# A change to a kernel

A Trainium2 kernel in raw Bass. Each change is traced through the code before it is run; then its result is given, and at the end why.

## The inputs

From the reference program:

~~~python
D_MODEL = 1024
BATCH = 1
SEQ = 2048
DEPTH = 1
DEC_BATCH = 8
DEC_SEQ = 8
PAST_LEN = 4096
PAGE_SIZE = 128
SSM_WIDTH = D_MODEL // 2
SSM_GROUP = 16
N_SSM_GROUPS = SSM_WIDTH // SSM_GROUP
SSM_STATE = 64
ATTN_WIDTH = D_MODEL - SSM_WIDTH
HEAD_DIM = 64
N_HEADS = ATTN_WIDTH // HEAD_DIM
N_KV_HEADS = 2
GQA = N_HEADS // N_KV_HEADS
KV_WIDTH = N_KV_HEADS * HEAD_DIM
IN_WIDTH = SSM_WIDTH + ATTN_WIDTH + 2 * KV_WIDTH
WINDOW = 128
BLOCK = 128
NUM_BUCKETS = 32
MAX_DISTANCE = 128
N_EXPERT_GROUPS = 4
EXPERTS_PER_GROUP = 4
N_EXPERTS = N_EXPERT_GROUPS * EXPERTS_PER_GROUP
TOP_K = 2
D_EXPERT = 256
N_MOD = 6
EPS = 1e-6
NEG_INF = -1e30
kernel_name = "hymba_s5_swa_sink_hmoe_decode_step"
~~~

The reference program's inputs, by name, type and shape:

~~~text
x_prompt: float32 [1, 2048, 1024]
x_sample: float32 [8, 8, 1024]
cache_k: float32 [1, 8, 128, 2, 64]
cache_v: float32 [1, 8, 128, 2, 64]
state_ssm_re: float32 [1, 8, 32, 64]
state_ssm_im: float32 [1, 8, 32, 64]
c_prompt: float32 [1, 1024]
c_sample: float32 [8, 1024]
rel_bias_table: float32 [32, 8]
w_ada: float32 [1, 1024, 6144]
b_ada: float32 [1, 6144]
g_pre_mix: float32 [1, 1024]
g_post_mix: float32 [1, 1024]
g_pre_ffn: float32 [1, 1024]
g_post_ffn: float32 [1, 1024]
w_in: float32 [1, 1024, 1280]
ssm_lam_re: float32 [1, 32, 64]
ssm_lam_im: float32 [1, 32, 64]
ssm_log_dt: float32 [1, 32]
ssm_b_re: float32 [1, 32, 64, 16]
ssm_b_im: float32 [1, 32, 64, 16]
ssm_c_re: float32 [1, 32, 16, 64]
ssm_c_im: float32 [1, 32, 16, 64]
ssm_d: float32 [1, 512]
w_glu: float32 [1, 512, 512]
b_glu: float32 [1, 512]
attn_sinks: float32 [1, 8]
g_ssm_out: float32 [1, 512]
g_attn_out: float32 [1, 512]
w_out: float32 [1, 1024, 1024]
w_group_router: float32 [1, 1024, 4]
b_group_router: float32 [1, 4]
w_expert_router: float32 [1, 1024, 4, 4]
b_expert_router: float32 [1, 4, 4]
w_exp_gate: float32 [1, 16, 1024, 256]
w_exp_up: float32 [1, 16, 1024, 256]
w_exp_down: float32 [1, 16, 256, 1024]
~~~

## The kernel

This version passes the check below. Parts that the changes do not touch are left out, as marked.

~~~python
import math
from contextlib import ExitStack
import numpy as np
import concourse.bass as bass
from concourse import mybir
F32 = mybir.dt.float32
F32R = mybir.dt.float32r
BF16 = mybir.dt.bfloat16
I32 = mybir.dt.int32
U32 = mybir.dt.uint32
ALU = mybir.AluOpType
ACT = mybir.ActivationFunctionType
AX = mybir.AxisListType
P = 128
D = 1024
KD = D // P
SEQ = 2048
DB, DT = 8, 8
NS = DB * DT
NPT = SEQ // P
NT = NPT + 1
TOK = NT * P
SW = 512
AW = 512
KVW = 128
INW = SW + AW + 2 * KVW
HD = 64
NG, GC, NST = 32, 16, 64
L = 8
NCH = SEQ // L
WIN = 128
NBUCKET = 32
NH, NKV, GQ = 8, 2, 4
NE, EPG, NEG_ = 16, 4, 4
DE = 256
EPS = 1e-6
MASKED = -1e30
class Semaphores:
    def __init__(self, nc):
        self.nc, self.held = nc, []
    def __enter__(self):
        return self
    def get(self, name):
        self.held.append(self.nc.alloc_semaphore(name=name))
# ... lines 45 to 52 left out
    def __init__(self, nc, top, tag):
        self.nc, self.top, self.tag, self.stack = nc, top, tag, ExitStack()
# ... lines 55 to 58 left out
    def sb(self, name, shape, dt=F32):
        return self.stack.enter_context(self.nc.sbuf_tensor(f"{self.tag}_{name}", shape, dt))
    def ps(self, name, shape, dt=F32):
        return self.stack.enter_context(self.nc.psum_tensor(f"{self.tag}_{name}", shape, dt))
    def sem(self, name):
        return self.top.get(f"{self.tag}_{name}")
    def block(self):
        return self.stack.enter_context(self.nc.Block())
class Routing:
    def place(self, nc, area, at):
        self.area, self.at = area, at
        own = lambda name, a, shape: nc.alloc_sbuf_tensor_at(f"route_{name}", shape, F32, offset=at + a * D * 4)
        self.wgu, self.wd, self.o = own("wgu", 0, [P, 12 * D]), own("wd", 12, [P, 6 * D]), own("o", 18, [P, 2, D])
    def fence(self, s):
        s.sb("below", [P, (self.at + s.nc.sbuf_base // -32 * 32) // 4])
        s.sb("area", [P, 2 * (2 + KD), D])
        assert s.nc.sbuf_base == self.at + 2 * (2 + KD) * D * 4
    def constants(self, s):
        self.first_gu = [s.sem(f"first_gu{e}") for e in range(NSL)]
        self.x2_stored, self.hn_stored = s.sem("x2_stored"), s.sem("hn_stored")
        self.rc, self.before = (s.stack.enter_context(s.nc.sbuf_tensor(f"route_{n}", [P, w], F32, side="right")) for n, w in (("rc", RCW), ("before", P)))
# ... lines 80 to 85 left out
class Steps:
    def __init__(self, eng, sem):
        self.eng, self.sem, self.base, self.n = eng, sem, 0, 0
# ... lines 89 to 96 left out
    nc.tensor.matmul(out, hi, w_hi, start=first, stop=False)
    nc.tensor.matmul(out, hi, w_lo, start=False, stop=False)
    return nc.tensor.matmul(out, lo, w_hi, start=False, stop=final)
def mod_row(T, row, r=0, n=P):
# ... lines 101 to 105 left out
REC = {}
_at = 0
for _n, _w in (("N", 192), ("M0", 16), ("M", 128), ("T", 128), ("MS", 128), ("COS", NCH), ("SIN", NCH), ("H0", DB)):
    REC[_n] = (_at, _w)
    _at += _w
RECW = _at + (-_at) % 8
# ... lines 112 to 119 left out
SR = NS + 32
NCK = NG // 2
# ... lines 122 to 128 stand in the diff
        proj = io
        x = s.sb("x", [P, 2, D])
        hl = s.sb("hl", [P, 2, 2, KD * P], F32R)
        hi, lo = (hl[:, :, n, :].rearrange("p b (k n) -> p b k n", k=KD) for n in range(2))
# ... lines 133 to 138 stand in the diff
        Ea, ES = E[:, 0:2048].rearrange("p (r g m) -> p r g m", r=2, m=16), E[:, 2048:].rearrange("p (r g m) -> p r g m", r=2, m=16)
# ... lines 140 to 145 left out
        cc_in = modP[:, 0, :].rearrange("p (r n h q) -> p r n h q", r=2, n=4, h=2)
# ... lines 147 to 153 stand in the diff
        NB, kq = s.sb("NB", [P, 2, 2, L, GC]), s.sb("kq", [GC, 2, 2, P])
# ... lines 155 to 167 stand in the diff
        (c_loaded, cleared, consts, c_ready, cT_done, cT_ready, mod_mm, mod_done, folded, params, bc_in, flipped) = (
# ... lines 169 to 171 left out
        unit_in = [s.sem(f"unit{n}") for n in range(4)]
# ... lines 173 to 179 stand in the diff
        reduced, sins, step, pstep, e_ready, singles = (s.sem(n) for n in ("reduced", "sins", "step", "pstep", "e_ready", "singles"))
        tt_zero, mats, n_out, kq_mm, kq_a, kq_v, tab_v, tab_p, small_out = (
            s.sem(n) for n in ("tt_zero", "mats", "n_out", "kq_mm", "kq_a", "kq_v", "tab_v", "tab_p", "small_out"))
        kq_moved = [s.sem("kq_moved0"), s.sem("kq_moved1")]
        kq_pool = [s.sem("kq_pool0"), s.sem("kq_pool1")]
        rec_out = [s.sem(f"rec_out{n}") for n in range(3)]
        blk = s.block()
        cols = ((0, 512), (512, 512), (1024, 256))
        xp = T["x_prompt"].rearrange("a (n p) d -> p (a n) d", p=P)
        xs = T["x_sample"].rearrange("b t d -> (b t) d")
        pv = T["proj"].rearrange("(n p) d -> p n d", p=P)
# ... lines 191 to 196 left out
        def R(b, name):
            a, n = REC[name]
            return rec[:, b, :, a:a + n]
# ... lines 200 to 204 left out
        def _(sp):
            def unit(u):
                if u >= 4:
# ... lines 208 to 215 stand in the diff
                    sp.wait_ge(rec_out[c % 3], c // 3 * 16)
                for j in range(0, L, 2):
# ... lines 218 to 257 left out
            for t in range(NPT):
                if t:
                    store(t - 1)
                if t == 3:
                    sp.wait_ge(tt_zero, 1)
                    sp.wait_ge(singles, 1)
                    sp.dma_start(T["r8"], V("rr", 2)[:, 1, :]).then_inc(small_out, 16)
# ... lines 265 to 273 stand in the diff
            for b in range(3):
                sp.wait_ge(rec_out[b], (NCK - b + 2) // 3 * 16)
        @blk.gpsimd
        def _(pool):
# ... lines 278 to 284 left out
            for h in range(2):
                at = 64 + 32 * h
# ... lines 287 to 302 left out
            for c in range(NCK):
# ... lines 304 to 306 left out
                wide = [P, 2, L, GC]
# ... lines 308 to 312 left out
                nc.gpsimd.tensor_tensor(R(b, "MS").rearrange("p g (t c) -> p g t c", t=L), a, d, ALU.subtract).then_inc(tab_p, 1)
                pool.wait_ge(tab_p, c * 2 + 1)
                wide = [P, 2, 16, 16]
# ... lines 316 to 318 left out
                nc.gpsimd.tensor_tensor(R(b, "SIN").rearrange("p g (a b) -> p g a b", a=16), a, d, ALU.add).then_inc(tab_p, 1)
# ... lines 320 to 324 left out
        def _(act):
            A = nc.scalar.activation
            def square(n):
                act.wait_ge(x_in[n % 2], n // 2 * 16 + 16)
                R = slice(0, NS) if n == 1 else slice(0, P)
# ... lines 330 to 332 left out
            def root(n):
                R = slice(0, NS) if n == 1 else slice(0, P)
# ... lines 335 to 407 left out
            for t in range(1, NPT):
# ... lines 409 to 415 left out
                for c in chunks_at(t - 1):
# ... lines 417 to 422 stand in the diff
                pe.wait_ge(unit_in[u % 4], u // 4 * 16 + 16)
                for a in range(4):
                    last = nc.tensor.matmul(mod_bank[32 * a:32 * a + 32, :], cT[:, u, :], w_bufs[:, u % 4, a * 512:(a + 1) * 512],
# ... lines 426 to 760 left out
                vec.tensor_tensor(R(b, "COS").rearrange("p g (a b) -> p g a b", a=16), x_, y_, ALU.subtract).then_inc(tab_v, 1)
# ... lines 762 to 808 left out
BW = 3 * WIN
RB = NH * BW
def bucket_onehot():
    out = np.zeros((NBUCKET + 1, BW), np.float32)
    half = NBUCKET // 2
    for m in range(BW):
        d = 2 * WIN - 1 - m
        if 0 <= d <= WIN:
            log = math.log(max(d, 1) / half) / math.log(WIN / half)
            out[d if d < half else min(half + int(log * (NBUCKET - half)), NBUCKET - 1), m] = 1.0
# ... lines 819 to 841 stand in the diff
    def spread(self, nc, pe, g):
        n = g - self.FIRST
        if n == 0:
            pe.wait_ge(self.widened, 1)
        if 1 <= n <= 2 * NH:
# ... lines 847 to 853 stand in the diff
            nc.scalar.activation(self.rows[:, h, c], self.bank[:, NCH + DB:NCH + DB + BW // 2], ACT.Copy).then_inc(self.moved, 1)
def bias_view(T, rows, head, keys):
    flat = T["bias_rows"].rearrange("p m -> (p m)")[P - 1:P - 1 + rows * (RB - 1)]
    return flat.rearrange("(q m) -> q m", m=RB - 1)[:, head * BW:head * BW + keys]
# ... lines 858 to 864 stand in the diff
        pv = T["proj"][:, SW:].rearrange("(n p) d -> p n d", p=P)
        sp.dma_start(self.sink[:, :], T["attn_sinks"][0, :].partition_broadcast(P)).then_inc(self.arrived, 16)
        sp.dma_start(self.qk[:, :, :], pv[:, 0:2, 0:AW + KVW]).then_inc(self.arrived, 16)
# ... lines 868 to 876 left out
    def finish(self, sp):
        sp.wait_ge(self.arrived, (2 + NH) * 16)
        sp.wait_ge(self.kv_stored, 4 * 16)
class ScanResults:
# ... lines 881 to 887 stand in the diff
        c = slice(b * SW // 4, (b + 1) * SW // 4)
        yp = T["y"][0:SEQ, :].rearrange("(i p j) c -> p i j c", i=2, j=L)
# ... lines 890 to 896 left out
    def store_rest(self, sp, T):
# ... lines 898 to 901 left out
        for r, part in enumerate(("re", "im")):
            c = slice(r * NST, (r + 1) * NST)
            sp.dma_start(T[f"o_ssm_{part}_prompt"][0, 0], self.fin[:, c]).then_inc(self.stored, 16)
            for n in range(2):
                dst = T[f"o_ssm_{part}_sample"].rearrange("a b g p -> (a b g) p")[n * P:(n + 1) * P, :]
                sp.dma_start(dst, self.fins[:, n, c]).then_inc(self.stored, 16)
# ... lines 908 to 932 stand in the diff
        last_ready, edges, fin_mm, fin_out, cT_out = (s.sem(n) for n in ("last_ready", "edges", "fin_mm", "fin_out", "cT_out"))
# ... lines 934 to 959 stand in the diff
                k, half = n % KD, n // KD
                width = 1024 if half else 2048
                sp.dma_start(w[:, n % 2, 0:width], T["w_ada"][0, k * P:(k + 1) * P, (half + 1) * 2048:(half + 1) * 2048 + width]).then_inc(w_in[n % 2], 16)
# ... lines 963 to 997 stand in the diff
                    first.load_tiles(sp, T)
# ... lines 999 to 1003 left out
        def _(act):
            C = nc.scalar.activation
            def gather(g):
                q = g % U5
# ... lines 1008 to 1023 stand in the diff
                    act.wait_ge(y_flipped, g - 1)
                C(yT[:, g % 2, :], ps_v[:, 0:NCH + DB], ACT.Copy).then_inc(yT_ready, 1)
                bias.move(nc, g)
            def spread(g):
# ... lines 1028 to 1034 stand in the diff
            for g in range(NG):
# ... lines 1036 to 1039 left out
                out(g)
# ... lines 1041 to 1047 stand in the diff
                if g:
                    pe.wait_ge(uT_ready, g)
                for i in range(2):
                    nc.tensor.transpose(ps_u[:, i, :], ug[:, q, i, :], ident[:, :])
                nc.tensor.transpose(ps_u[:, 2, 0:DB], ug[0:DB, q, 2, :], ident[0:DB, 0:DB]).then_inc(flipped, 1)
# ... lines 1053 to 1075 stand in the diff
                    pe.wait_ge(y_out, g)
                for i in range(2):
                    nc.tensor.transpose(ps_y[:, i * P:(i + 1) * P], yT[:, g % 2, i * P:(i + 1) * P], ident[:, :])
# ... lines 1079 to 1085 stand in the diff
                    last = nc.tensor.transpose(ps_s[:, 0, (n + 1) * P:(n + 2) * P], ss[:, 4 * n:4 * n + 4, :].rearrange("q b g -> q (b g)"), ident[:, :])
# ... lines 1087 to 1111 left out
        def _(pool):
# ... lines 1113 to 1123 left out
            for g in range(NG):
                par = g % 2
                pool.wait_ge(g_ready, g + 1)
                if g == 0:
# ... lines 1128 to 1134 stand in the diff
        def _(dve):
# ... lines 1136 to 1143 stand in the diff
                if g >= U5:
# ... lines 1145 to 1155 stand in the diff
                vec.tensor_tensor(w1[:, par, :], ps_s[:, par, 0:NCH], cos, ALU.mult).then_inc(turned, 1)
                vec.tensor_tensor(w2[:, par, :], ps_w[:, par, 0:NCH], sin, ALU.mult).then_inc(turned, 1)
# ... lines 1158 to 1175 left out
            for g in range(NG):
# ... lines 1177 to 1181 left out
                if g == 17:
                    modulation(0)
                    vec.tensor_tensor(mod[0:64, 0, :], mod[0:64, 0, :], gains[0:64, 0, :], ALU.mult).then_inc(folded, 1)
# ... lines 1185 to 1190 stand in the diff
            vec.tensor_copy(fins[:, :, :], ps_s[:, 0, P:3 * P].rearrange("p (n q) -> p n q", n=2)).then_inc(fin_out, 1)
# ... lines 1192 to 1194 left out
RG = 32
class MixingWeights:
    def __init__(self, held, plan):
        sb = held.sb
        self.w_rt, self.b_rt = sb("w_rt", [P, KD, RG]), sb("b_rt", [P, NR])
        self.b_glu, self.g_s, self.g_a = sb("b_glu", [P, SW]), sb("g_s", [P, SW]), sb("g_a", [P, AW])
        self.mod = sb("mod", [P, 2, 3, D])
        at = -(-held.nc.sbuf_base // 32) * 32
        area = sb("area", [P, 2 * (2 + KD), D], F32R)
        plan.place(held.nc, area, at)
        self.hi, self.lo = area[:, 0:2 + KD, :], area[:, 2 + KD:, :]
        self.glu_hi, self.glu_lo = (a[:, 0:2, :].rearrange("p a (b n) -> p (a b) n", b=2) for a in (self.hi, self.lo))
        self.out_hi, self.out_lo = (a[:, 2:, :] for a in (self.hi, self.lo))
        self.raw = None
        self.even, self.odd, self.rounded, self.rest, self.rows_in, self.smods, self.padded = (
            held.sem(n) for n in ("even", "odd", "rounded", "rest", "rows_in", "smods", "padded"))
    def keep(self, held):
        sb = held.sb
        self.y, self.at, self.z2 = sb("y", [P, 2, SW]), sb("at", [P, 2, AW]), sb("z2", [P, 2, SW])
    def load(self, sp, T):
        by_row = lambda a: a.rearrange("a (k p) n -> p (a k) n", p=P)
        for dst, name in ((self.b_glu, "b_glu"), (self.g_s, "g_ssm_out"), (self.g_a, "g_attn_out")):
            sp.dma_start(dst[:, :], T[name][0, :].partition_broadcast(P)).then_inc(self.rows_in, 16)
        for r in range(3):
            sp.dma_start(self.mod[:, 0, r, :], mod_row(T, 2 + r)).then_inc(self.rows_in, 16)
        sp.dma_start(self.w_rt[:, :, 0:NEG_], by_row(T["w_group_router"])).then_inc(self.rows_in, 16)
        sp.dma_start(self.w_rt[:, :, NEG_:NR], T["w_expert_router"].rearrange("a (k p) g e -> p (a k) (g e)", p=P)).then_inc(self.rows_in, 16)
        sp.dma_start(self.b_rt[:, 0:NEG_], T["b_group_router"][0, :].partition_broadcast(P)).then_inc(self.rows_in, 16)
        sp.dma_start(self.b_rt[:, NEG_:], T["b_expert_router"].rearrange("a g e -> (a g e)").partition_broadcast(P)).then_inc(self.rows_in, 16)
# ... lines 1224 to 1256 left out
    def __init__(self, s):
        sb = s.sb
        self.raw, self.qkv = sb("raw", [P, 2, D]), sb("s_qkv", [P, AW + 2 * KVW])
        self.kc, self.vc, self.vn = sb("s_kc", [P, DB, KVW]), sb("s_vc", [P, DB, KVW]), sb("s_vn", [DT, DB, KVW])
        self.kT = sb("s_kT", [P, DB, WIN + DT])
        self.width = 2 * D + AW + 2 * KVW + 3 * DB * KVW + DB * (WIN + DT)
# ... lines 1263 to 1267 left out
        ident, bias, sink, qk = first.ident, first.bias, first.sink, first.qk
# ... lines 1269 to 1282 left out
        ps_s, ps_q, ps_t, ps_o = s.ps("ps_s", [P, 4, 512]), s.ps("ps_q", [P, 512]), s.ps("ps_t", [P, 2, 512]), s.ps("ps_o", [P, 512])
# ... lines 1284 to 1293 left out
        pv = T["proj"][:, SW:].rearrange("(n p) d -> p n d", p=P)
# ... lines 1295 to 1300 left out
            def load(t):
                sp.wait_ge(k_flipped, PLACE[t - 2] + 1)
                sp.dma_start(qk[:, t % 2, :], pv[:, t, 0:AW + KVW]).then_inc(tile_in[t % 2], 16)
            def store(p):
                sp.wait_ge(o_out, p + 1)
                if ORDER[p] == "S":
                    sp.dma_start(T["attn_s"], s_o).then_inc(s_stored, 16)
                else:
                    t = ORDER[p]
                    sp.dma_start(av[:, t, :], o[:, t % 2, :]).then_inc(tile_out[t % 2], 16)
# ... lines 1311 to 1648 left out
def mixing(nc, T, top, m, lg, plan, ident):
    with Stage(nc, top, "mx") as s:
        w_rt, b_glu, g_s, g_a, mod = m.w_rt, m.b_glu, m.g_s, m.g_a, m.mod
        y, at, x = m.y, m.at, s.sb("x", [P, 2, D])
# ... lines 1653 to 1666 left out
        S = {n: s.sem(n) for n in names}
# ... lines 1668 to 1671 left out
            def __init__(self, i, k):
                self.t, self.par, self.q = i * 2 + k, k % 2, i + k // 2
                self.last = isinstance(i, int) and self.t == LAST
            def sem(self, name):
                return S[f"{name}_{'odd' if self.par else 'even'}"]
        def run(eng, step, pairs=HALF - 1):
# ... lines 1678 to 1712 left out
            def store(u):
                sp.wait_ge(S["hn_ready"], u.t + 1)
                sp.dma_start(x2v[:, bass.ds(u.t, 1), :], x[:, u.par, :].unsqueeze(1)).then_inc(u.sem("stx"), 16)
                sp.dma_start(hnv[:, bass.ds(u.t, 1), :], hn[:, u.par, :].unsqueeze(1)).then_inc(u.sem("sth"), 16)
# ... lines 1717 to 1777 left out
# ... lines 1778 to 1793 stand in the diff
# ... lines 1794 to 1804 left out
            def parts(u):
# ... lines 1806 to 1811 left out
            def step(before2, before, tile, after, after2):
                if before:
# ... lines 1814 to 1827 stand in the diff
                    round_z(after2)
# ... lines 1829 to 1847 left out
            A(hnT[:, 0:4, :], ps_t[:, 0, :].rearrange("p (k n) -> p k n", k=4), ACT.Copy).then_inc(S["n_moved_a"], 1)
            parts(Tile(0, LAST))
# ... lines 1850 to 1860 stand in the diff
                dve.wait_ge(S["z_hi"], u.t + 1)
                vec.tensor_tensor(lo, ps_z[:, :].rearrange("p (k n) -> p k n", k=4), hi.bitcast(F32), ALU.subtract).then_inc(S["z_moved"], 1)
            def move_h(u):
                for h in range(2):
                    part = slice(4 * h, 4 * h + 4)
# ... lines 1866 to 1874 stand in the diff
                dve.wait_ge(S["r34"], u.t + 1)
                vec.scalar_tensor_tensor(hc[:, u.par, 0:SW], o4[:, :], st[:, u.par, 6:7], g_s[:, :], ALU.mult, ALU.mult)
# ... lines 1877 to 1903 left out
            def logits(u):
                dve.wait_ge(S["folded"], u.t + 1)
                vec.tensor_tensor(lg[:, bass.ds(u.t, 1), :], ps_g[:, P:P + NR].unsqueeze(1), m.b_rt[:, :].unsqueeze(1), ALU.add).then_inc(S["lg_used"], 1)
            def step(before2, before, tile, after, after2):
# ... lines 1908 to 1922 stand in the diff
                    move_z(after2)
                if after:
# ... lines 1925 to 1927 left out
            first = Tile(0, 0)
# ... lines 1929 to 1949 left out
        def _(pe):
# ... lines 1951 to 1961 left out
            def glu(u, routed=None, meanwhile=None, hi=zT[:, :, :], lo=z_lo[:, :, :]):
                pe.wait_ge(S["z_moved"], u.t + 1)
                pe.wait_ge(S["glu_used"], u.t + 1)
                if routed:
                    pe.wait_ge(S["part_moved"], routed.t + 1)
                for k in range(4):
                    if meanwhile and k == 1:
                        flip_z(meanwhile)
                    last = three_products(nc, ps_g[:, :], hi[:, k, :], lo[:, k, :], m.glu_hi[:, k, :], m.glu_lo[:, k, :], k == 0, k == 3)
                last.then_inc(S["glu_done"], 1)
# ... lines 1972 to 2033 left out
NTILE = (PAIRS + NE * (P - 1)) // P
# ... lines 2035 to 2044 left out
RC = {}
# ... lines 2046 to 2052 left out
    parts = {"iota": np.tile(np.arange(P), (P, 1)), "tile": np.tile(np.arange(NT), (P, 2)), "order": np.tile([8, 4, 2, 1], (P, 1)),
             "keep": np.tile((np.arange(NT) > 0).astype(int), (P, NE)), "q": q[:, None] + 1, "nowhere": q[:, None] + TOK + 1, "place": np.arange(NTILE) * P + q[:, None], "tau": np.tile(np.arange(NTILE), (P, 1))}
# ... lines 2055 to 2060 left out
def moe(nc, T, top, lg, plan_in):
    E16 = [P, NT, NE]
    with Stage(nc, top, "ex") as s:
        rc, before = plan_in.rc, plan_in.before
# ... lines 2065 to 2072 left out
        A = s.sb("A", E16, BF16)
# ... lines 2074 to 2077 left out
        rowf, none, rows, to = s.sb("rowf", [P, NTILE]), s.sb("none", [P, NTILE]), s.sb("rows", [P, NTILE], U32), s.sb("to", [P, NTILE], U32)
        eq2, wt2, wt = s.sb("eq2", [P, 2]), s.sb("wt2", [P, 2]), s.sb("wt", [P, U])
        et, plan = s.sb("et", [1, 3, NTILE]), s.sb("plan", [1, 3, NTILE], I32)
        ident, ones16 = s.sb("ident", [P, P]), s.sb("ones16", [P, NE])
# ... lines 2082 to 2107 left out
        junk = wd[:, 3 * D:4 * D]
        names = ("x2_in G2_in G2_samples eps_set warm tailed hit tiled tiled_late numbered tail_out weighed wt_ready to_ready summed rooted rstd gained gain_moved y_pool g_ready y_ready y_out cleared5 consts5 w5_in mm5 mod5 row5 out5 ident_in step de exped hot counted planned matched turned rows_ready x_flipped x_moved_a x_moved_v w_rounded w_split d_rounded d_split a_split gu_done th_ready "
                 "sg_ready a_ready a_flipped a_moved d_done o_out_a st_even st_odd").split()
        S = {n: s.sem(n) for n in names}
        ps_r, ps_c, ps_i = ps_o[:, 0:NT * NE], ps_o[:, 512:512 + NT * NE], ps_a[:, 0:2 * NTILE]
        C = {n: rc[:, a:a + w] for n, (a, w) in RC.items()}
# ... lines 2114 to 2130 left out
        sem = lambda name, par: S[f"{name}_{'odd' if par else 'even'}"]
# ... lines 2132 to 2236 left out
                chain.then(nc.gpsimd.tensor_scalar(eq2[:, :], x[:, n, D + 2:], C["place"][:, t:t + 1], None, ALU.is_equal))
# ... lines 2238 to 2241 left out
            def store(t):
                pool.wait_ge(S["o_out_a"], t * 2 + 4)
                if t:
                    pool.wait_ge(sem("st", (t - 1) % 2), ((t - 1) // 2 + 2) * 16)
                pool.indirect_dma_start(T["acc"], bass.IndirectOffsetOnAxis(to[:, t:t + 1], 0), o[:, t % 2, :], None, compute_op=ALU.add).then_inc(sem("st", t % 2), 16)
# ... lines 2247 to 2411 left out
            vec.tensor_tensor(A[:, :, :], OH[:, 0, :, :], OH[:, 1, :, :], ALU.add).then_inc(S["hot"], 1)
# ... lines 2413 to 2546 left out
        def _(pe):
# ... lines 2548 to 2571 left out
            def gate_up(t, n):
                pe.wait_ge(S["x_moved_v"], t * 2 + 2)
                pe.wait_ge(S["w_split"], (t + NSL + 1) * PARTS)
                for k in range(KD):
                    at = slice(k * 2 * DE, (k + 1) * 2 * DE)
# ... lines 2577 to 2583 left out
            def down(t):
# ... lines 2585 to 2587 left out
                for c in range(2):
                    at = slice(c * 512, (c + 1) * 512)
# ... lines 2590 to 2626 left out
def hybrid_layer(nc, T):
    for name, (shape, dt) in SCRATCH.items():
        T[name] = nc.dram_tensor(f"scratch_{name}", shape, dt).ap()
    early = Semaphores(nc)
    with Semaphores(nc) as top, Stage(nc, None, "kept") as kept, Stage(nc, top, "route") as route:
# ... lines 2632 to 2641 stand in the diff
# ... lines 2642 to 2662 left out
    arrays, T = {}, {}
# ... lines 2664 to 2666 left out
        T[name] = nc.dram_tensor(f"in_{name}_dram", a.shape, mybir.dt.from_np(a.dtype), kind="ExternalInput").ap()
    for name, shape in OUTS:
# ... lines 2669 to 2672 left out
~~~

## The check

Each version is built for the chip and then run in the instruction-level simulator with its race detector on. The run must end, and the outputs must be finite and agree with the reference within bounds. A version can fail by a data race, a semaphore race, a deadlock, NaN or inf, wrong values, a read of memory that it has not written, or a refusal by the build. The simulator fills memory that was never written with NaN and refuses most reads of bytes that still belong to an earlier tile.

## Change 1, to the kernel above

~~~diff
--- before.py
+++ after.py
@@ -122,7 +122,7 @@
 def chunks_at(t):
     until = lambda n: min(NCK, max(0, 4 * (n - 2) // 3))
     return range(until(t - 1), until(t))
-def front(nc, T, top, cT):
+def front(nc, T, top, cT, ident, ahead):
     with Stage(nc, top, "fr") as s:
         whi, wlo = s.sb("whi", [P, KD, INW], F32R), s.sb("wlo", [P, KD, INW], F32R)
         io = s.sb("io", [P, 2, INW])
@@ -133,6 +133,7 @@
         w = s.sb("w", [P, 8192])
         w_bufs = w[:, :].rearrange("p (b n) -> p b n", b=4)
         rec = w[:, 0:6 * RECW].rearrange("p (b g w) -> p b g w", b=3, g=2)
+        at_E = -(-nc.sbuf_base // 32) * 32
         E = s.sb("E", [P, 3 * 1024])
         raw = [io[:, 0, :], io[:, 1, :], E[:, 0:INW], E[:, INW:2 * INW]] + [w_bufs[:, n, 0:INW] for n in range(4)]
         t3, t4 = w[:, 6 * RECW:6 * RECW + 512], w[:, 6 * RECW + 512:6 * RECW + 1024]
@@ -147,7 +148,7 @@
         h_in = modP[:, 1, 0:512].rearrange("p (n x r q) -> p n x r q", n=2, x=2, r=2)
         lam_in = modP[0:NG, 1, 512:768].rearrange("p (r h q) -> p r h q", r=2, h=2)
         d_in = modP[0:NG, 1, 768:768 + GC]
-        ident, junk = s.sb("ident", [P, P]), s.sb("junk", [P, D], BF16)
+        junk = s.sb("junk", [P, D], BF16)
         st = s.sb("st", [P, 4, 4])
         t1, t2 = s.sb("t1", [P, 512]), s.sb("t2", [P, 512])
         modB, gain = t1, t2
@@ -155,13 +156,16 @@
         sgn = s.sb("sgn", [P, 1])
         v = s.sb("v", [P, 40, NG])
         vi = s.sb("vi", [P, 2, NG], I32)
+        at_B = -(-nc.sbuf_base // 32) * 32
         Bm, Cm, Bb = s.sb("Bm", [P, 2, NG, GC]), s.sb("Cm", [P, 2, NG, GC]), s.sb("Bb", [P, 2, NG, GC])
         pw = s.sb("pw", [P, 2, L + 1, NG])
         PP, QQ = s.sb("PP", [P, L + 1, NG]), s.sb("QQ", [P, L + 1, NG])
         PS, QS = s.sb("PS", [P, L + 1, NG]), s.sb("QS", [P, L + 1, NG])
         PR, QR = s.sb("PR", [P, L, NG]), s.sb("QR", [P, L, NG])
         h0, hpre = s.sb("h0", [P, 2, DB, NG]), Bm[:, 0, 0:2 * DB, :].rearrange("p (b h) c -> p b (h c)", h=2)
+        room = nc.sbuf_base
         d_c = s.sb("d_c", [GC, NG])
+        assert at_B <= ahead.place(nc, s, at_E, room)
         ps_t, ps_m, ps_x = s.ps("ps_t", [P, 2, 512]), s.ps("ps_m", [P, 3, 512]), s.ps("ps_x", [P, 3, 512])
         ps_n, ps_k = (ps_x[:, 1:3, n * 256:(n + 1) * 256].rearrange("p b (g n) -> p b g n", g=2) for n in (0, 1))
         mod_bank = ps_x[:, 0, :]
@@ -173,7 +177,7 @@
         w_in = [s.sem(f"w_in{n}") for n in range(KD)]
         rounded, rest = s.sem("rounded"), s.sem("rest")
         x_in = [s.sem("x_even"), s.sem("x_odd")]
-        stored = [s.sem("st_even"), s.sem("st_odd")]
+        stored, last_u = [s.sem("st_even"), s.sem("st_odd")], s.sem("last_u")
         squared, meaned, rooted, rstd_ready = (s.sem(n) for n in ("squared", "meaned", "rooted", "rstd"))
         hn_ready, t_done, moved_a, moved_v = s.sem("hn_ready"), s.sem("t_done"), s.sem("moved_a"), s.sem("moved_v")
         mm_done, out_a, out_v = s.sem("mm_done"), s.sem("out_a"), s.sem("out_v")
@@ -208,8 +212,11 @@
                     sp.wait_ge(mod_mm, u - 3)
                 sp.dma_start(w_bufs[:, u % 4, :], T["w_ada"][0, u * P:(u + 1) * P, 0:2048]).then_inc(unit_in[u % 4], 16)
             def store(t):
-                sp.wait_ge(out_v, t + 3 if t == NPT - 1 else t + 1)
+                sp.wait_ge(out_v, t + 1)
                 sp.dma_start(pv[:, t, :], proj[:, (t + 1) % 2, :]).then_inc(stored[(t + 1) % 2], 16)
+            def store_last(t, c, parts, done):
+                sp.wait_ge(out_v, t + parts)
+                sp.dma_start(pv[:, t, c], proj[:, (t + 1) % 2, c]).then_inc(done, 16)
             def spread(c):
                 sp.wait_ge(kq_v, c * 2 + 2)
                 if c >= 3:
@@ -265,9 +272,12 @@
                     sp.dma_start(T["hpre"], hpre.rearrange("q b g -> q (b g)")).then_inc(small_out, 16)
                 for c in chunks_at(t - 1):
                     spread(c)
+                if t == NPT - 1:
+                    store_last(t, slice(0, SW), 1, last_u)
                 for c in chunks_at(t - 1):
                     store_rec(c)
-            store(NPT - 1)
+            store_last(NPT - 1, slice(SW, INW), 3, stored[0])
+            sp.wait_ge(last_u, 16)
             sp.wait_ge(stored[0], 8 * 16)
             sp.wait_ge(stored[1], 8 * 16)
             sp.wait_ge(small_out, 32)
@@ -417,6 +427,19 @@
                     tables(c)
                 if t < NPT - 1:
                     out(t)
+            act.wait_ge(tab_v, NCK * 2)
+            act.wait_ge(tab_p, NCK * 2)
+            act.wait_ge(n_out, NCK * 3)
+            act.wait_ge(small_out, 32)
+            ahead.load_first_rows(act, T)
+            for c in range(2):
+                act.wait_ge(rec_out[c], 16)
+            ahead.load_records(act, T)
+            for par in range(2):
+                act.wait_ge(stored[par], NT // 2 * 16)
+            ahead.load_later_rows(act, T)
+            act.wait_ge(last_u, 16)
+            ahead.load_last_rows(act, T)
         @blk.tensor
         def _(pe):
             def unit(u):
@@ -819,23 +842,59 @@
         else:
             out[NBUCKET, m] = 1.0
     return out
+RS = 5
+class ScanAhead:
+    def place(self, nc, s, at_u, room):
+        at_rec = (room - (RS * RECW + NG) * 4) // 32 * 32
+        here = lambda n, shape, at: nc.alloc_sbuf_tensor_at(f"ahead_{n}", shape, F32, offset=at)
+        self.at_u, self.at_rec = at_u, at_rec
+        self.u, self.us = here("u", [P, 2, L, P], at_u), here("us", [DB, L, P], at_u + 2 * L * P * 4)
+        self.rec, self.r8 = here("rec", [P, RS, RECW], at_rec), here("r8", [P, NG], at_rec + RS * RECW * 4)
+        self.u_in, self.us_in, self.r8_in = s.sem("ahead_u"), s.sem("ahead_us"), s.sem("ahead_r8")
+        self.rec_in = [s.sem(f"ahead_rec{n}") for n in range(RS)]
+        return at_rec
+    def fence(self, s):
+        base = -(-s.nc.sbuf_base // 32) * 32
+        assert base <= self.at_u, (base, self.at_u)
+        s.sb("ahead", [P, (self.at_u - base) // 4 + 3 * L * P])
+    def load_rows(self, eng, T, i, p):
+        up = T["proj"][0:SEQ, 0:P].rearrange("(i p j) c -> p i j c", i=2, j=L)
+        eng.dma_start(self.u[p, i, :, :], up[p, i, :, :]).then_inc(self.u_in, 16)
+    def load_first_rows(self, eng, T):
+        self.load_rows(eng, T, 0, slice(0, P))
+        eng.dma_start(self.us[:, :, :], T["proj"][SEQ:SEQ + NS, 0:P].rearrange("(b j) c -> b j c", j=L)).then_inc(self.us_in, 16)
+        eng.dma_start(self.r8[:, :], T["r8"]).then_inc(self.r8_in, 16)
+    def load_records(self, eng, T):
+        for g in range(4):
+            eng.dma_start(self.rec[:, g, :], T["rec"][g]).then_inc(self.rec_in[g], 16)
+    def load_later_rows(self, eng, T):
+        self.load_rows(eng, T, 1, slice(0, P - P // L))
+    def load_last_rows(self, eng, T):
+        self.load_rows(eng, T, 1, slice(P - P // L, P))
 class AttentionBias:
     FIRST = 2
-    def __init__(self, s, bank):
-        self.tab, self.wide, self.hot = s.sb("tab", [NBUCKET + 1, NH]), s.sb("wide", [NBUCKET + 1, NH, P]), s.sb("hot", [NBUCKET + 1, BW])
+    def __init__(self, s):
+        self.tab, self.hot = s.sb("tab", [NBUCKET + 1, NH]), s.sb("hot", [NBUCKET + 1, BW], F32R)
+    def place(self, s, bank):
+        self.hi, self.lo = s.sb("wide_hi", [NBUCKET + 1, NH, P], F32R), s.sb("wide_lo", [NBUCKET + 1, NH, P], F32R)
         self.rows, self.bank = s.sb("rows", [P, NH, BW]), bank
-        self.loaded, self.masked, self.widened, self.moved = (s.sem(n) for n in ("tab_loaded", "masked", "widened", "bias_moved"))
+        self.loaded, self.masked, self.rounded, self.widened, self.moved = (s.sem(n) for n in ("tab_loaded", "masked", "wide_rounded", "widened", "bias_moved"))
     def load(self, sp, T):
         sp.dma_start(self.tab[0:NBUCKET, :], T["rel_bias_table"]).then_inc(self.loaded, 16)
-        sp.dma_start(self.hot[:, :], T["onehot"]).then_inc(self.loaded, 16)
+        sp.dma_start(self.rows[0:NBUCKET + 1, 0, :], T["onehot"]).then_inc(self.loaded, 16)
     def store(self, sp, T, stored):
         sp.wait_ge(self.moved, 2 * NH)
         sp.dma_start(T["bias_rows"], self.rows[:, :, :].rearrange("p h m -> p (h m)")).then_inc(stored, 16)
+    def mask(self, nc):
+        nc.vector.memset(self.tab[NBUCKET:NBUCKET + 1, :], MASKED).then_inc(self.masked, 1)
     def widen(self, nc, dve):
-        nc.vector.memset(self.tab[NBUCKET:NBUCKET + 1, :], MASKED).then_inc(self.masked, 1)
         dve.wait_ge(self.loaded, 32)
         dve.wait_ge(self.masked, 1)
-        nc.vector.tensor_copy(self.wide[:, :, :], self.tab[:, :].unsqueeze(2).broadcast_to([NBUCKET + 1, NH, P])).then_inc(self.widened, 1)
+        tab = self.tab[:, :].unsqueeze(2).broadcast_to([NBUCKET + 1, NH, P])
+        nc.vector.tensor_copy(self.hot[:, :], self.rows[0:NBUCKET + 1, 0, :])
+        nc.vector.tensor_scalar(self.hi[:, :, :], tab, 1.0, None, ALU.mult).then_inc(self.rounded, 1)
+        dve.wait_ge(self.rounded, 1)
+        nc.vector.scalar_tensor_tensor(self.lo[:, :, :], tab, 1.0, self.hi[:, :, :].bitcast(F32), ALU.mult, ALU.subtract).then_inc(self.widened, 1)
     def part(self, g):
         n = g - self.FIRST
         return (n // 2, slice(n % 2 * BW // 2, (n % 2 + 1) * BW // 2)) if 0 <= n < 2 * NH else None
@@ -847,7 +906,9 @@
             pe.wait_ge(self.moved, n)
         if self.part(g):
             h, c = self.part(g)
-            nc.tensor.matmul(self.bank[:, NCH + DB:NCH + DB + BW // 2], self.wide[:, h, :], self.hot[:, c], start=True, stop=True)
+            at = slice(NCH + DB, NCH + DB + BW // 2)
+            nc.tensor.matmul(self.bank[:, at], self.hi[:, h, :], self.hot[:, c], start=True, stop=False)
+            nc.tensor.matmul(self.bank[:, at], self.lo[:, h, :], self.hot[:, c], start=False, stop=True)
     def move(self, nc, g):
         if self.part(g):
             h, c = self.part(g)
@@ -858,7 +919,7 @@
 class AttentionFirst:
     def __init__(self, held):
         sb = held.sb
-        self.ident, self.sink, self.bias = sb("ident", [P, P]), sb("sink", [P, NH]), sb("bias", [P, NH, 2 * WIN])
+        self.sink, self.bias = sb("sink", [P, NH]), sb("bias", [P, NH, 2 * WIN])
         self.qk = sb("qk", [P, 2, AW + KVW])
         self.arrived, self.kv_stored, self.scan_stored = held.sem("first"), held.sem("kv_stored"), held.sem("scan_stored")
     def load_tiles(self, sp, T):
@@ -881,7 +942,7 @@
     def __init__(self, s, stored):
         sb = s.sb
         self.fin, self.fins, self.mod = sb("fin", [NG, P]), sb("fins", [P, 2, P]), sb("mod", [P, 2, 512])
-        self.u, self.us = sb("u", [P, 2, L, SW]), sb("us", [DB, L, SW])
+        self.u, self.us = sb("u", [P, 2, L, SW - P]), sb("us", [DB, L, SW - P])
         self.y, self.ys = sb("y", [P, 2, L, SW]), sb("ys", [DB, L, SW])
         self.stored = stored
     def store_y(self, sp, T, b):
@@ -908,25 +969,26 @@
     def all_stored(self, eng):
         eng.wait_ge(self.stored, 23 * 16)
 U5 = 4
-def s5(nc, T, top, cT, first, proj_stored):
+def s5(nc, T, top, cT, first, proj_stored, ahead):
     with Stage(nc, top, "s5") as s:
         ident, swap = first.ident, s.sb("swap", [P, P])
         res = first.results = ScanResults(s, first.scan_stored)
         u, us, y, ys, fin, fins, mod = res.u, res.us, res.y, res.ys, res.fin, res.fins, res.mod
-        rec = s.sb("rec", [P, U5, RECW])
+        rec, r8 = ahead.rec, ahead.r8
         ug = s.sb("ug", [P, U5, 3, P])
         uT, yT = s.sb("uT", [P, U5, NCH + DB]), s.sb("yT", [P, 2, NCH + DB])
         w1, w2, G = s.sb("w1", [P, 2, NCH]), s.sb("w2", [P, 2, NCH]), s.sb("G", [P, 2, NCH])
         A, B = s.sb("A", [P, 2, NCH + DB]), s.sb("B", [P, 2, NCH])
-        r8 = s.sb("r8", [P, NG])
         lastA, lastB, ss = s.sb("lastA", [P, NG]), s.sb("lastB", [P, NG]), s.sb("ss", [P, DB, NG])
         hp = s.sb("hp", [P, DB, NG])
-        w, gains = s.sb("w", [P, 2, 2048]), s.sb("gains", [P, 2, 512])
+        w, bias = s.sb("w", [P, 2, 2048]), AttentionBias(s)
+        ahead.fence(s)
+        gains = s.sb("gains", [P, 2, 512])
         ps_u, ps_s, ps_w = s.ps("ps_u", [P, 3, P]), s.ps("ps_s", [P, 2, 512]), s.ps("ps_w", [P, 2, 512])
         ps_v, ps_y, ps_f = s.ps("ps_v", [P, 512]), s.ps("ps_y", [P, 512]), s.ps("ps_f", [P, 512])
-        loaded, tail_in, bias_out = s.sem("loaded"), s.sem("tail_in"), s.sem("bias_out")
-        rec_in = [s.sem(f"rec{q}") for q in range(U5)]
-        u_first, u_rest = s.sem("u_first"), s.sem("u_rest")
+        tail_in, bias_out = s.sem("tail_in"), s.sem("bias_out")
+        rec_in = ahead.rec_in
+        u_in = s.sem("u_in")
         ug_ready, flipped, uT_ready = s.sem("ug_ready"), s.sem("flipped"), s.sem("uT_ready")
         states, y_done, yT_ready, y_flipped, y_out = (s.sem(n) for n in ("states", "y_done", "yT_ready", "y_flipped", "y_out"))
         turned, added, g_ready, a_ready, b_ready, h_ready = (s.sem(n) for n in ("turned", "added", "g_ready", "a_ready", "b_ready", "h_ready"))
@@ -934,26 +996,31 @@
         edges0, lastb_ready = s.sem("edges0"), s.sem("lastb_ready")
         w_in, mod_mm, mod_done, cleared, consts, folded = (
             [s.sem("w0"), s.sem("w1")], s.sem("mod_mm"), s.sem("mod_done"), s.sem("cleared"), s.sem("consts"), s.sem("folded"))
-        bias = AttentionBias(s, ps_v)
+        bias.place(s, ps_v)
+        assert nc.sbuf_base <= ahead.at_rec, (nc.sbuf_base, ahead.at_rec)
         blk = s.block()
         up = T["proj"][0:SEQ, 0:SW].rearrange("(i p j) c -> p i j c", i=2, j=L)
         usv = T["proj"][SEQ:SEQ + NS, 0:SW].rearrange("(b j) c -> b j c", j=L)
-        CB = SW // 4
         NUNIT = 2 * KD
         def R(q, name):
             a, n = REC[name]
             return rec[:, q, a:a + n]
         def cols(g):
             return slice(g * GC, (g + 1) * GC)
+        def u_of(g):
+            if g < L:
+                return ahead.u[:, :, :, cols(g)], ahead.us[:, :, cols(g)]
+            return u[:, :, :, cols(g - L)], us[:, :, cols(g - L)]
         @blk.sync
         def _(sp):
             def load_rec(g):
-                if g >= U5:
-                    sp.wait_ge(y_done, g - U5 + 1)
-                sp.dma_start(rec[:, g % U5, :], T["rec"][g]).then_inc(rec_in[g % U5], 16)
-            def load_u_rest():
+                if g >= RS:
+                    sp.wait_ge(y_done, g - RS + 1)
+                sp.dma_start(rec[:, g % RS, :], T["rec"][g]).then_inc(rec_in[g % RS], 16)
+            def load_u():
                 for i in range(2):
-                    sp.dma_start(u[:, i, :, CB:], up[:, i, :, CB:]).then_inc(u_rest, 16)
+                    sp.dma_start(u[:, i, :, :], up[:, i, :, P:]).then_inc(u_in, 16)
+                sp.dma_start(us[:, :, :], usv[:, :, P:]).then_inc(u_in, 16)
             def load_w(n):
                 if n >= 2:
                     sp.wait_ge(mod_mm, n - 1)
@@ -963,35 +1030,27 @@
             def store_y(b):
                 sp.wait_ge(y_out, (b + 1) * 8)
                 res.store_y(sp, T, b)
-            sp.dma_start(u[:, 0, :, 0:CB], up[:, 0, :, 0:CB]).then_inc(u_first, 16)
-            sp.dma_start(ident[:, :], T["ident"]).then_inc(loaded, 16)
-            sp.dma_start(us[:, :, :], usv).then_inc(loaded, 16)
+            bias.load(sp, T)
+            load_rec(4)
+            load_w(0)
             sp.wait_ge(proj_stored, (NT // 2 + 1) * 16)
-            sp.dma_start(u[:, 1, :, 0:CB], up[:, 1, :, 0:CB]).then_inc(u_first, 16)
-            load_rec(0)
-            load_rec(1)
-            sp.dma_start(r8[:, :], T["r8"]).then_inc(tail_in, 16)
+            load_u()
+            load_w(1)
             sp.dma_start(hp[:, :, :].rearrange("q b g -> q (b g)"), T["hpre"]).then_inc(tail_in, 16)
             sp.dma_start(swap[:, :], T["swap"]).then_inc(tail_in, 16)
-            load_rec(2)
-            bias.load(sp, T)
-            load_rec(3)
-            load_w(0)
-            load_u_rest()
-            load_w(1)
             sp.dma_start(T["cT"], cT[:, :, :].rearrange("p k n -> p (k n)")).then_inc(cT_out, 16)
-            for g in range(U5, NG):
+            for g in range(RS, NG):
                 load_rec(g)
                 if g % 2 and g // 2 < NUNIT:
                     load_w(g // 2)
-                if g == 22:
+                if g == 23:
                     bias.store(sp, T, bias_out)
-                if g == 25:
+                if g == 26:
                     sp.wait_ge(bias_out, 16)
                     first.load_bias(sp, T)
                 if g == 18 or g == 22:
                     first.keep_cache(sp, T, "k" if g == 18 else "v")
-                if g == 21:
+                if g == 22:
                     sp.wait_ge(folded, 1)
                     res.store_gate_and_shift(sp, T)
                 if g == 26:
@@ -1008,16 +1067,18 @@
                 if g >= U5:
                     act.wait_ge(flipped, g - U5 + 1)
                 if g == 0:
-                    act.wait_ge(u_first, 32)
-                if g == 8:
-                    act.wait_ge(u_rest, 32)
-                C(ug[:, q, 0:2, :].rearrange("p i (j c) -> p i j c", j=L), u[:, :, :, cols(g)], ACT.Copy).then_inc(ug_ready, 1)
-                C(ug[0:DB, q, 2, :].rearrange("p (j c) -> p j c", j=L), us[:, :, cols(g)], ACT.Copy).then_inc(ug_ready, 1)
+                    act.wait_ge(ahead.u_in, 3 * 16)
+                    act.wait_ge(ahead.us_in, 16)
+                if g == L:
+                    act.wait_ge(u_in, 3 * 16)
+                u_g, us_g = u_of(g)
+                C(ug[:, q, 0:2, :].rearrange("p i (j c) -> p i j c", j=L), u_g, ACT.Copy).then_inc(ug_ready, 1)
+                C(ug[0:DB, q, 2, :].rearrange("p (j c) -> p j c", j=L), us_g, ACT.Copy).then_inc(ug_ready, 1)
             def before(g):
                 if g >= 2:
                     act.wait_ge(y_done, g - 1)
-                act.wait_ge(rec_in[g % U5], g // U5 * 16 + 16)
-                C(A[:, g % 2, NCH:], R(g % U5, "H0"), ACT.Copy).then_inc(h_ready, 1)
+                act.wait_ge(rec_in[g % RS], g // RS * 16 + 16)
+                C(A[:, g % 2, NCH:], R(g % RS, "H0"), ACT.Copy).then_inc(h_ready, 1)
             def out(g):
                 act.wait_ge(y_done, g + 1)
                 if g >= 2:
@@ -1028,7 +1089,6 @@
                 act.wait_ge(y_flipped, g + 1)
                 C(y[:, :, :, cols(g)], ps_y[:, 0:2 * P].rearrange("p (i j c) -> p i j c", i=2, j=L), ACT.Copy)
                 C(ys[:, :, cols(g)], ps_y[0:DB, 2 * P:3 * P].rearrange("p (j c) -> p j c", j=L), ACT.Copy).then_inc(y_out, 1)
-            act.wait_ge(loaded, 2 * 16)
             for g in range(3):
                 gather(g)
             before(0)
@@ -1041,7 +1101,6 @@
                 spread(g)
         @blk.tensor
         def _(pe):
-            pe.wait_ge(loaded, 2 * 16)
             def flip(g):
                 q = g % U5
                 pe.wait_ge(ug_ready, g * 2 + 2)
@@ -1053,23 +1112,23 @@
             def contribute(g):
                 q = g % U5
                 pe.wait_ge(uT_ready, g + 1)
-                pe.wait_ge(rec_in[q], g // U5 * 16 + 16)
+                pe.wait_ge(rec_in[g % RS], g // RS * 16 + 16)
                 if g >= 2:
                     pe.wait_ge(turned, g * 3 - 3)
-                a = REC["N"][0]
-                nc.tensor.matmul(ps_s[:, g % 2, 0:NCH + DB], rec[:, q, a:a + P], uT[:, q, :], start=True, stop=True)
-                nc.tensor.matmul(ps_w[:, g % 2, 0:NCH], rec[:, q, a + NST:a + NST + P], uT[:, q, 0:NCH], start=True, stop=True).then_inc(states, 1)
+                a, r = REC["N"][0], g % RS
+                nc.tensor.matmul(ps_s[:, g % 2, 0:NCH + DB], rec[:, r, a:a + P], uT[:, q, :], start=True, stop=True)
+                nc.tensor.matmul(ps_w[:, g % 2, 0:NCH], rec[:, r, a + NST:a + NST + P], uT[:, q, 0:NCH], start=True, stop=True).then_inc(states, 1)
             def back(g):
-                q, par = g % U5, g % 2
+                q, r, par = g % U5, g % RS, g % 2
                 if g:
                     pe.wait_ge(yT_ready, g)
                 bias.spread(nc, pe, g)
-                nc.tensor.matmul(ps_v[:, 0:NCH + DB], R(q, "T"), uT[:, q, :], start=True, stop=False)
+                nc.tensor.matmul(ps_v[:, 0:NCH + DB], R(r, "T"), uT[:, q, :], start=True, stop=False)
                 pe.wait_ge(b_ready, g + 1)
-                nc.tensor.matmul(ps_v[:, 0:NCH], R(q, "MS"), B[:, par, :], start=False, stop=False)
+                nc.tensor.matmul(ps_v[:, 0:NCH], R(r, "MS"), B[:, par, :], start=False, stop=False)
                 pe.wait_ge(a_ready, g + 1)
                 pe.wait_ge(h_ready, g + 1)
-                nc.tensor.matmul(ps_v[:, 0:NCH + DB], R(q, "M"), A[:, par, :], start=False, stop=True).then_inc(y_done, 1)
+                nc.tensor.matmul(ps_v[:, 0:NCH + DB], R(r, "M"), A[:, par, :], start=False, stop=True).then_inc(y_done, 1)
             def unflip(g):
                 pe.wait_ge(yT_ready, g + 1)
                 if g:
@@ -1079,7 +1138,7 @@
                 nc.tensor.transpose(ps_y[0:DB, 2 * P:3 * P], yT[:, g % 2, NCH:], ident[:, :]).then_inc(y_flipped, 1)
             def last_states():
                 pe.wait_ge(edges, 1)
-                pe.wait_ge(tail_in, 3 * 16)
+                pe.wait_ge(tail_in, 2 * 16)
                 nc.tensor.matmul(ps_s[0:NG, 0, 0:P], lastA[:, :], ident[:, :], start=True, stop=False)
                 nc.tensor.matmul(ps_s[0:NG, 0, 0:P], lastB[:, :], swap[:, :], start=False, stop=True)
                 for n in range(2):
@@ -1128,7 +1187,7 @@
                     pool.wait_ge(edges0, 1)
                 if g >= 2:
                     pool.wait_ge(y_done, g - 1)
-                sin = R(g % U5, "SIN")
+                sin = R(g % RS, "SIN")
                 nc.gpsimd.tensor_tensor(lastB[:, g:g + 1], G[:, par, NCH - 1:], sin[:, NCH - 1:], ALU.mult).then_inc(lastb_ready, 1)
                 nc.gpsimd.tensor_tensor(B[:, par, 1:], G[:, par, 0:NCH - 1], sin[:, 0:NCH - 1], ALU.mult).then_inc(b_ready, 1)
         @blk.vector
@@ -1136,8 +1195,8 @@
             vec = nc.vector
             vec.memset(A[:, :, 0:1], 0.0)
             vec.memset(B[:, :, 0:1], 0.0).then_inc(edges0, 1)
+            bias.mask(nc)
             dve.wait_ge(edges0, 1)
-            dve.wait_ge(loaded, 2 * 16)
             def turn(g):
                 q = g % U5
                 dve.wait_ge(flipped, g + 1)
@@ -1145,11 +1204,11 @@
                     dve.wait_ge(y_done, g - U5 + 1)
                 vec.tensor_copy(uT[:, q, :], ps_u[:, :, :].rearrange("p i n -> p (i n)")[:, 0:NCH + DB]).then_inc(uT_ready, 1)
             def scan(g):
-                q, par = g % U5, g % 2
-                cos, sin = R(q, "COS"), R(q, "SIN")
+                r, par = g % RS, g % 2
+                cos, sin = R(r, "COS"), R(r, "SIN")
                 dve.wait_ge(states, g + 1)
                 if g == 0:
-                    dve.wait_ge(tail_in, 3 * 16)
+                    dve.wait_ge(ahead.r8_in, 16)
                 if g >= 2:
                     dve.wait_ge(b_ready, g - 1)
                     dve.wait_ge(lastb_ready, g - 1)
@@ -1185,6 +1244,7 @@
             dve.wait_ge(last_ready, NG)
             dve.wait_ge(turned, 3 * NG)
             dve.wait_ge(lastb_ready, NG)
+            dve.wait_ge(tail_in, 2 * 16)
             vec.tensor_tensor(ss[:, :, :], ss[:, :, :], hp[:, :, :], ALU.add).then_inc(edges, 1)
             dve.wait_ge(fin_mm, 1)
             vec.tensor_copy(fin[:, :], ps_s[0:NG, 0, 0:P]).then_inc(fin_out, 1)
@@ -1778,16 +1838,19 @@
         @blk.scalar
         def _(act):
             A = nc.scalar.activation
-            def gelu(u):
+            def gelu_square(u):
                 act.wait_ge(u.sem("in"), (HALF + 2) * 32 if u.last else u.q * 32 + 32)
                 A(sq[:, :], y[:, u.par, :], ACT.Square).then_inc(S["sq_ready"], 1)
+            def gelu_tanh(u):
                 act.wait_ge(S["w_ready"], u.t + 1)
                 A(th1[:, :], gw[:, :], ACT.Tanh).then_inc(S["th1_ready"], 1)
             def square_attn(u):
                 A(j4[:, :], at[:, u.par, :], ACT.Square, accum_out=st[:, u.par, 5:6]).then_inc(S["ss5"], 1)
-            def glu(u):
+            def glu(u, following=None):
                 act.wait_ge(S["glu_used"], u.t + 2)
                 A(th2[:, :], gv[:, :], ACT.Tanh, scale=0.5).then_inc(S["th2_ready"], 1)
+                if following:
+                    gelu_tanh(following)
                 act.wait_ge(S["o_ready"], u.t + 1)
                 A(j3[:, :], o4[:, :], ACT.Square, accum_out=st[:, u.par, 4:5]).then_inc(S["ss34"], 1)
             def square_mix(u):
@@ -1814,14 +1877,14 @@
                     square_mix(before)
                 if after:
                     square_attn(after)
+                if after2:
+                    gelu_square(after2)
                 if before:
                     square_x2(before)
                 if after:
-                    glu(after)
+                    glu(after, after2)
                 else:
                     square_mix(tile)
-                if after2:
-                    gelu(after2)
                 if before:
                     move(before, hnT, "n_flipped", "n_moved_a")
                 if after2:
@@ -1850,11 +1913,12 @@
         @blk.vector
         def _(dve):
             vec = nc.vector
-            def gelu(u):
+            def gelu_argument(u):
                 dve.wait_ge(S["sq_ready"], u.t + 1)
                 vec.tensor_scalar(gq[:, :], sq[:, :], GELU_C * 0.044715, GELU_C, ALU.mult, ALU.add).then_inc(S["g_step"], 1)
                 dve.wait_ge(S["g_step"], u.t + 1)
                 vec.tensor_tensor(gw[:, :], gq[:, :], y[:, u.par, :], ALU.mult).then_inc(S["w_ready"], 1)
+            def gelu_product(u):
                 dve.wait_ge(S["th1_ready"], u.t + 1)
                 vec.scalar_tensor_tensor(z2[:, u.par, :], th1[:, :], 1.0, y[:, u.par, :], ALU.add, ALU.mult).then_inc(S["z_ready"], 1)
             def move_z(u, hi=zT[:, :, :], lo=z_lo[:, :, :]):
@@ -1866,9 +1930,11 @@
                     dve.wait_ge(S["h_moved_a"], u.t * 2 + h + 1)
                     vec.tensor_tensor(h_lo[:, part, :], ps_t[:, h, :].rearrange("p (k n) -> p k n", k=4), hT[:, part, :].bitcast(F32),
                                       ALU.subtract).then_inc(S["h_moved_v"], 1)
-            def glu(u):
+            def glu(u, following=None):
                 dve.wait_ge(S["glu_done"], u.t + 1)
                 vec.scalar_tensor_tensor(gv[:, :], ps_g[:, :], 0.5, b_glu[:, :], ALU.mult, ALU.add).then_inc(S["glu_used"], 1)
+                if following:
+                    gelu_argument(following)
                 dve.wait_ge(S["th2_ready"], u.t + 1)
                 vec.scalar_tensor_tensor(o4[:, :], th2[:, :], 1.0, z2[:, u.par, :], ALU.add, ALU.mult).then_inc(S["o_ready"], 1)
             def norms(u):
@@ -1908,15 +1974,15 @@
                 if before:
                     residual(before)
                 if after:
-                    glu(after)
+                    glu(after, after2)
                 if before:
                     modulated(before)
+                if after2:
+                    gelu_product(after2)
                 if after:
                     norms(after)
                 if before2:
                     logits(before2)
-                if after2:
-                    gelu(after2)
                 if before:
                     move(before, hnT, "n_flipped", "n_moved_v")
                 if after2:
@@ -2632,10 +2698,12 @@
         lg = kept.sb("lg", [P, NT, NR])
         with Semaphores(nc) as late, Stage(nc, late, "held") as held:
             cT = held.sb("cT", [P, KD, 32])
-            proj_stored = front(nc, T, early, cT)
+            ident = held.sb("ident", [P, P])
+            ahead = ScanAhead()
+            proj_stored = front(nc, T, early, cT, ident, ahead)
             first = AttentionFirst(held)
-            first.spare = cT
-            s5(nc, T, early, cT, first, proj_stored)
+            first.spare, first.ident = cT, ident
+            s5(nc, T, early, cT, first, proj_stored, ahead)
             with Stage(nc, late, "mw") as weights:
                 plan = Routing()
                 mw = MixingWeights(weights, plan)
~~~

### Trace

1. The hunks in order.
- front: `ident` becomes a parameter; `at_E`, `at_B` and `room` are recorded; `ahead.place` overlays tensors on E and on the B/C tables.
- front, sync and scalar: tile 15's store is split over `last_u` and `stored[0]`; the scalar queue gains early loads of proj rows, r8 and records 0 to 3.
- `ScanAhead` is new. `AttentionBias` goes to F32R hi/lo with onehot staged in `rows`.
- s5: `u`/`us` shrink by 128 columns, the record ring becomes RS = 5, `loaded` goes, `tail_in` drops to 2 DMAs, and load points shift.
- mixing: gelu is split and interleaved with glu on ScalarE and VectorE.
- hybrid_layer: `ident` lives in `held`.

2. Do the overlays fit their hosts? `u` takes 2\*8\*128\*4 = 8192 bytes and `us` 4096, together 12288. E is 3\*1024\*4 = 12288, an exact fit. RECW = 192+16+128+128+128+256+256+8 = 1112, so rec plus r8 take (5\*1112+32)\*4 = 22368. Between `at_B` and `room` lie 3\*4096 + 2304 + 4\*1152 + 2\*1024 + 2048 = 23296. `at_rec` is then about `at_B` + 928, so the assert holds, and r8 ends by `room`.

3. Does the s5 fence hold? Count from the base F after `ident`. Front reaches `at_E` at 81920+10240+8192+16384+32768 = 149504. s5 before the fence: AttentionFirst 13344, swap 512, results 91648, ug 6144, uT 4224, yT 2112, w1/w2/G 6144, A 2112, B 2048, lastA/lastB 256, ss and hp 2048, w 16384, tab 32, hot 1536. The sum is 148544, which is 960 below `at_u`. The fence ends at 161792. Adding gains 4096, hi and lo 8192 and rows 12288 gives 186368.

4. Is `at_rec` at or above 186368? From 161792: modP 8192 (its row holds r\*n\*h\*q = 1024 values), junk 2048, st 64, t1/t2 4096, NB 2048, kq 2048, sgn 32, v 5120, vi 256. That is 185696; plus 928 it is 186624. The assert holds by 256 bytes, and any tensor in the left-out lines only widens this. Front's own total does not grow, since `ident` only moved.

5. Are E and the tables dead when the loads land? The scalar queue waits `tab_v` 32, `tab_p` 32, `n_out` 48 and `small_out` 32. `tab_p` gets two increments per c, 32 over NCK = 16, the last for SIN. hpre is a view of Bm's first 1024 bytes and may overlap the record region; `small_out` 32 needs both the r8 and the hpre store complete. The other table readers sit in left-out lines; the printed waits cover the final chunk.

6. Is DRAM written before the early reads? Rows with i=0 are tiles 0 to 7; `load_first_rows` has no `stored` wait. proj has two buffers, and ScalarE's `out(14)` reuses the one tile 12 left. The reuse wait is in left-out lines, but it must cover every tile through 12 and the samples. Later rows p 0:112 are rows 1024 to 1919, tiles 8 to 14. They wait for both `stored` at 128: stored[0] holds samples plus tiles 1..13, stored[1] the even tiles. Rows 1920 to 2047 are tile 15 and wait for `last_u` 16.

7. Can the 128 or `rec_out` waits be met by a different DMA? Tile 15's second store increments `stored[0]`, but its buffer is rewritten only after tile 13's store. `rec_out[0]` at 16: the c=3 store comes after `spread(3)`, which itself waits for 16. No mixing. The final `rec_out` counts of (NCK-b+2)//3\*16 confirm one DMA per c.

8. Does `store_last` come too soon or block? It waits `out_v` 16 for columns 0:512, where cols[0] is (0, 512); the rest waits 18, as before. It precedes `store_rec(14)` and `store_rec(15)`. Tables 14 and 15 need slots whose stores (c=11, 12) were queued at earlier t, so nothing waits on the delayed ones. `proj_stored` at (8+1)\*16 = 144 is samples, seven odd tiles and tile 15's rest. Columns 0:512 are covered by sync's `last_u` wait in front.

9. The ring of five. g=0..3 come from front and 4 from `load_rec(4)`; g=5 waits `y_done` 1, the last user of slot 0. g=17 is slot 2, consumer wait 3\*16+16 = 64, its fourth load. g=31 is slot 1 and waits `y_done` 27. uT and ug stay on U5 = 4, and the PE uses `r` for rec and `q` for uT. `load_w(2)` falls at g=5 and `load_w(15)` at g=31: all 16 still load.

10. u split: g<8 reads `ahead.u` after 48 and 16; at g=8 ScalarE waits `u_in` 48, three DMAs. `tail_in` now carries hp and swap; the PE waits 32 before swap, VectorE waits 32 before hp, and r8 has its own wait. Each full count is awaited, which the Trainium skill's DMA page requires.

11. Bias: rows[0:33,0] is DMA-filled, copied into hot, and overwritten by `move` only after the PE waited `widened`. VectorE is strict FIFO and the widened instruction follows the copy. lo reads hi after `rounded`; both inputs start at partition 0. The row 32 memset is ordered by `masked`. The pair start=True then start=False closes before T's start in the same bank, so clearing the has_written bits, which the skill's PSUM page puts over the whole bank, harms nothing. Onehot is exact, and hi+lo keeps the table's precision.

12. Mixing: is there a cycle? ScalarE: `gelu_square(after2)`, `square_x2(before)`, th2, `gelu_tanh` waits `w_ready`, then `o_ready`. VectorE: residual, gv, `gelu_argument` waits `sq_ready`, gw, then th2, o4. Each wait meets an earlier instruction of the other queue. sq is reused after `w_ready` of the previous tile, gw after its `th1_ready`, and th1 after the in-order product. `gelu_square` now needs after2's y before VectorE reaches `modulated(before)`; a sync queue storing `before` ahead of that load would block. That queue's order is left out, as are the scratch aliases, so neither supports a fault.

13. No printed line yields a fault. The riskiest new access is the scalar queue overwriting E and the tables while front still runs, closed by the `tab_v`/`tab_p`/`n_out`/`small_out` waits. What stays open is the unseen load order in mixing. The forecast is a pass.

Verdict before the run: it passes the check (chance of passing: 73 in 100).

### Result

The version failed with a data race.

~~~text
RaceCondition: Single-core race (core 0)
WRITE(s5_y) without proper synchronization with prior op READ(fr_io) that updates fr_st_even to 144, but this WRITE only waited on fr_st_even >= 128. The prior op is SDMA packets on HWDGE queue of SP (qSPDynamicHW) engines 0,1,2,3,4,5,6,7,8,9,10,11,12,13,14,15 (#135 on engine 0).
Prior Instruction I-329 :  SP DMACopy wait:S[fr_out_v]>=18 out=[dt.float32@scratch_proj_set+2458112:[[1280, 128], [1, 768]]] in=[dt.float32@fr_io_set+512:[[2560, 128], [1, 768]]] queue=qSPDynamicHW mode=Copy oob_is_err=True cce_op=AluOpType.bypass single_packet=False ant_dge_precooked=True  update:S[fr_st_even]+=16
Current Instruction I-3701 : ACT Activation wait:S[s5_y_flipped]>=1 out=[dt.float32@s5_y_set:[[8192, 128], [512, 16], [1, 16]]] in=[dt.float32@s5_ps_y_set:[[512, 128], [1, 256]], 0, 1, 0] func=ActivationFunctionType.Copy 
~~~

## Trying a fix

The DMA in the message is `store_last(NPT - 1, slice(SW, INW), 3, stored[0])`: it reads 768 columns of `fr_io` from element 512 and brings `fr_st_even` to 144. Front waits only for `8 * 16`, or 128. In s5, ScalarE writes `y` with no further wait on that semaphore. Counted from the trace's base, `y` fills bytes 56352 to 89120, and the DMA reads bytes 83968 to 87040. Before the change ScalarE was ordered by `u_first` 32, whose second load sync issued after `proj_stored` 144. The change replaced it by `ahead.u_in` and `ahead.us_in`; neither follows that store, and `u_in` comes only at g = 8. A repair can put the wait for 144 before the first `y` write. Placing it there keeps the early gathers and sync loads. The other printed early s5 writes lie off `io`.

~~~diff
--- before.py
+++ after.py
@@ -1088,4 +1088,6 @@
             def spread(g):
                 act.wait_ge(y_flipped, g + 1)
+                if g == 0:
+                    act.wait_ge(proj_stored, (NT // 2 + 1) * 16)
                 C(y[:, :, :, cols(g)], ps_y[:, 0:2 * P].rearrange("p (i j c) -> p i j c", i=2, j=L), ACT.Copy)
                 C(ys[:, :, cols(g)], ps_y[0:DB, 2 * P:3 * P].rearrange("p (j c) -> p j c", j=L), ACT.Copy).then_inc(y_out, 1)
~~~

At 144 all nine transfers counted by `stored[0]` have completed, so the first `y` write follows the read of `fr_io`, and later writes follow in ScalarE's order. The store was issued in front and needs nothing from s5, so the wait cannot close a cycle; no later increment is printed. No space changes. The remaining risk is a fault hidden by the first, most likely in the mixing stage, whose load order and scratch aliases are left out. Chance of passing: 82 in 100.

The patched version passed the check.

The run confirms that a wait for 144 before the first `y` write closes the race; the patched version was not run on a chip. It is a cure, at the price that ScalarE's queue stands there until front's last store completes. One claim is too wide: of "The other printed early s5 writes lie off `io`", `ys` starts at 89120, within `io`'s buffer 1, though off buffer 0. Buffer 1's eight stores are all counted in `stored[1]`, and front waits for their full 128, so that overlap is ordered.

## Why change 1 failed

The Trainium skill's DMA page makes the full completion increment the sign that a DMA has finished, so a compute engine that reuses its source bytes should have it, directly or through another engine's wait. On a chip a late read could put `y` values into `proj`.

The trace in hindsight. Step 8 held the number that mattered and used it for DRAM only: "`proj_stored` at (8+1)\*16 = 144 is samples, seven odd tiles and tile 15's rest." The same increment also marks the end of the DMA's read of `io`. The step never asked which s5 tensor lies on those bytes, or which engine still waits for 144.

Step 10 listed the new waits of group 0, 48 and 16, and closed on data arrival. It did not ask what `act.wait_ge(u_first, 32)` had also ordered. Step 3 had already added up the s5 layout; stopping that sum at `y` would have shown the overlap.

Step 13 named overwrites of E and the tables as the riskiest access. It looked at the new overlays, not at the old overlap of s5 with front. Its sentence "No printed line yields a fault" is false: the store, the waits and the sizes of `io` and `y` are all printed. The sums of steps 2 and 3 and the ring counts of step 9 recount correctly.

To carry over. When a change feeds a stage from early loads and so drops a wait on the previous stage's last DMA, list every engine that got its order through that wait. For each, check every write that nothing else orders against the SBUF bytes the DMA still reads, and every read or write of the DRAM that the DMA writes.
